# A change to a kernel

A Trainium2 kernel in raw Bass. Each change is traced through the code before it is run; then its result is given, and at the end why.

## The inputs

From the reference program:

~~~python
D_MODEL = 1024
BATCH = 1
SEQ = 1024
DEPTH = 2
N_META = 16
CONV_WIDTH = 4
NORM_EPS = 1e-6
RG_WIDTH = 2 * D_MODEL
RG_BLOCK = 256
RG_BLOCKS = RG_WIDTH // RG_BLOCK
RG_C = 8.0
DN_HEAD_DIM = 128
DN_QK_HEADS = D_MODEL // DN_HEAD_DIM
DN_V_HEADS = 2 * DN_QK_HEADS
DN_QK_WIDTH = DN_QK_HEADS * DN_HEAD_DIM
DN_V_WIDTH = DN_V_HEADS * DN_HEAD_DIM
DN_CONV_CH = 2 * DN_QK_WIDTH + DN_V_WIDTH
DN_PROJ = DN_CONV_CH + DN_V_WIDTH + 4 * DN_V_HEADS
CHUNK = 64
N_A_LAYERS = (DEPTH + 1) // 2
N_B_LAYERS = DEPTH // 2
kernel_name = "hybrid_rglru_gdn_meta_encoder"
_drawn_inputs = setup_inputs
def setup_inputs(seed: int = 0) -> dict:
    key = jax.random.key(seed)
    ks = jax.random.split(key, 16)
    nrm = jax.random.normal
    f32 = jnp.float32
    a0 = jax.random.uniform(ks[8], (N_A_LAYERS, 2, RG_WIDTH), f32, 0.9, 0.999)
    dt = jax.random.uniform(ks[13], (N_B_LAYERS, 2, DN_V_HEADS), f32, 0.001, 0.1)
    return {
        "x": nrm(ks[0], (BATCH, SEQ, D_MODEL), f32),
        "meta_tokens": nrm(ks[1], (N_META, D_MODEL), f32),
        "norm_w": 1.0 + 0.1 * nrm(ks[2], (DEPTH, 2, D_MODEL), f32),
        "rg_w_in": nrm(ks[3], (N_A_LAYERS, D_MODEL, 2 * RG_WIDTH), f32) * D_MODEL ** -0.5,
        "rg_conv_w": nrm(ks[4], (N_A_LAYERS, CONV_WIDTH, RG_WIDTH), f32) * CONV_WIDTH ** -0.5,
        "rg_conv_b": 0.01 * nrm(ks[5], (N_A_LAYERS, RG_WIDTH), f32),
        "rg_gate_w": nrm(ks[6], (N_A_LAYERS, 2, 2, RG_BLOCKS, RG_BLOCK, RG_BLOCK), f32) * RG_BLOCK ** -0.5,
        "rg_gate_b": 0.1 * nrm(ks[7], (N_A_LAYERS, 2, 2, RG_BLOCKS, RG_BLOCK), f32),
        "rg_lambda": jnp.log(a0) - jnp.log1p(-a0),
        "rg_w_out": nrm(ks[9], (N_A_LAYERS, RG_WIDTH, D_MODEL), f32) * RG_WIDTH ** -0.5,
        "dn_w_in": nrm(ks[10], (N_B_LAYERS, D_MODEL, DN_PROJ), f32) * D_MODEL ** -0.5,
        "dn_conv_w": nrm(ks[11], (N_B_LAYERS, CONV_WIDTH, DN_CONV_CH), f32) * CONV_WIDTH ** -0.5,
        "dn_a_log": jnp.log(jax.random.uniform(ks[12], (N_B_LAYERS, 2, DN_V_HEADS), f32, 1.0, 16.0)),
        "dn_dt_bias": jnp.log(jnp.expm1(dt)),
        "dn_norm_w": 1.0 + 0.1 * nrm(ks[14], (N_B_LAYERS, DN_HEAD_DIM), f32),
        "dn_w_out": nrm(ks[15], (N_B_LAYERS, DN_V_WIDTH, D_MODEL), f32) * DN_V_WIDTH ** -0.5,
    }
def setup_inputs(seed=0):
    import zlib
    import numpy as np
    out = dict(_drawn_inputs(seed))
    spreads = {}
    factors = {}
    for name, (base, spread) in spreads.items():
        noise = np.random.default_rng([zlib.crc32(name.encode()), seed]).standard_normal(out[name].shape)
        drawn = base * np.exp(spread * noise) if base else spread * noise
        out[name] = __import__('jax').numpy.asarray(drawn.astype(out[name].dtype))
    for name, factor in factors.items():
        out[name] = (out[name] * factor).astype(out[name].dtype)
    return out
~~~

## The kernel

This version passes the check below. Parts that the changes do not touch are left out, as marked.

~~~python
import math
from contextlib import ExitStack
import numpy as np
import concourse.bass as bass
from concourse import mybir
F32 = mybir.dt.float32
F32R = mybir.dt.float32r
ALU = mybir.AluOpType
ACT = mybir.ActivationFunctionType
P = 128
D = 1024
KT = D // P
SEQ, META = 1024, 16
T = SEQ + META
CH = 104
NC = T // CH
PIECES = [(0, 416), (416, 416), (832, 208)]
# ... lines 18 to 21 left out
QK_HEADS = 8
V_HEADS = 16
EPS = 1e-6
LEVELS = 7
# ... lines 26 to 29 left out
class Phase(ExitStack):
# ... lines 31 to 34 left out
    def semaphore(self, name):
        self.sems.append(self.enter_context(self.nc.semaphore(name)))
# ... lines 37 to 63 left out
    def __init__(self, sem, per=0, start=1):
        self.sem, self.per, self.start = sem, per, start
    def at(self, n, k):
        return n * self.per + (self.start + k)
# ... lines 68 to 76 left out
        ps = top.enter_context(nc.psum_tensor("ps", [P, 8, 512], F32))
        c = {
            "ident": sb(top, "ident", [P, P]),
            "ones": sb(top, "ones", [P, P]),
            "upto": sb(top, "upto", [CH, 2, CH]),
            "after": sb(top, "after", [CH, 2, CH]),
# ... lines 83 to 116 left out
def setup(nc, sb, ps, c, x, meta_tokens, norm_w, rg_conv_w, rg_conv_b, rg_gate_b, rg_lambda,
          dn_conv_w, dn_norm_w, h_dram):
    with Phase(nc) as s:
# ... lines 120 to 122 left out
        sem = lambda n: s.semaphore(n)
# ... lines 124 to 217 left out
        def _(e):
            for k in range(NC):
                e.wait_ge(row_t, k + 1)
                src = ps[:, 2 * (k % 2):2 * (k % 2) + 2, 0:4 * CH].rearrange("p a (b t) -> p a b t", t=CH)
                dst = ht[:, :, k * CH:(k + 1) * CH].rearrange("p (a b) t -> p a b t", b=4)
# ... lines 223 to 241 left out
        sem = lambda n: s.semaphore(n)
# ... lines 243 to 276 left out
def norms(nc, sb, ps, c, tag, h_dram, y_dram, post, pre, yhi, ylo, out=None):
    par = c["par"]
    with Phase(nc) as s:
        ht = sb(s, tag + "_h", [P, KT, T])
        yt = sb(s, tag + "_y", [P, KT, T]) if y_dram is not None else None
        sq = sb(s, tag + "_sq", [P, 2, T])
        rn = sb(s, tag + "_rn", [P, 2, T])
        tmp = sb(s, tag + "_tmp", [P, 2, T])
        orow = sb(s, tag + "_orow", [CH, 2, D])
        sem = lambda n: s.semaphore(tag + n)
        h_in = [sem(f"h_in{k}") for k in range(KT)]
        y_in = [sem(f"y_in{k}") for k in range(KT)]
        squared, summed, ln_done, rn_done = sem("squared"), sem("summed"), sem("ln"), sem("rn")
# ... lines 290 to 292 left out
        turned, row_done, out_done = sem("turned"), sem("row_done"), [sem("out0"), sem("out1")]
# ... lines 294 to 317 left out
        def _(e):
            for r, src in enumerate(rounds):
# ... lines 320 to 331 left out
                for i, (t0, tn) in enumerate(PIECES):
                    e.activation(rn[:, r, t0:t0 + tn], ps[:, 3 * r + i, 0:tn], ACT.Sqrt,
                                 scale=1.0 / D, bias=c["eps"][:, 0:1]).then_inc(ln_done, 1)
# ... lines 335 to 396 left out
class Weights:
# ... lines 398 to 406 left out
        self.split = s.counter(tag + "_w_split", per, 2)
# ... lines 408 to 410 left out
        for view, src in pairs:
            e.dma_start(view(self.raw[:, j % 2, :]), src).then_inc(self.loaded[j % 2].sem, 16)
    def split_unit(self, e, n, j, tile, used):
        slot = j % 2
        e.wait_ge(self.loaded[slot].sem, self.loaded[slot].at(n, 16 * sum(self.parts[slot:j + 1:2])))
        e.wait_ge(tile.sem, tile.at(n, used))
        hold(e, self.passed)
        e.tensor_copy(self.hi[:, slot, :], self.raw[:, slot, :]).then_inc(self.hi_done.sem, 1)
        e.wait_ge(self.hi_done.sem, self.hi_done.at(n, j + 1))
        e.tensor_tensor(self.lo[:, slot, :], self.raw[:, slot, :], self.hi[:, slot, :], ALU.subtract) \
            .then_inc(self.split.sem, 1)
def project(e, ps, bank, wt, blocks, moving, first=True, last=True):
    end = len(blocks) - 1
    for k, ((slot, col), (mhi, mlo)) in enumerate(zip(blocks, moving)):
        whi, wlo = wt.hi[:, slot, col:col + P], wt.lo[:, slot, col:col + P]
        for i, (t0, tn) in enumerate(PIECES):
            o = ps[:, bank + i, 0:tn]
            e.matmul(o, whi, mhi[:, t0:t0 + tn], start=(first and k == 0), stop=False)
            e.matmul(o, whi, mlo[:, t0:t0 + tn], start=False, stop=False)
            ins = e.matmul(o, wlo, mhi[:, t0:t0 + tn], start=False, stop=(last and k == end))
    return ins
def halves(ps, bank, row):
    yield ps[:, bank:bank + 2, 0:416], row[:, 0:832].rearrange("p (a t) -> p a t", a=2)
    yield ps[:, bank + 2, 0:208], row[:, 832:T]
def conv_taps(e, acc, xpad, weight, sem, n, base):
    for j in (1, 2, 3):
        e.scalar_tensor_tensor(acc, xpad[:, j:j + T], weight(j), acc, ALU.mult, ALU.add) \
            .then_inc(sem.sem, 1)
        e.wait_ge(sem.sem, sem.at(n, base + j))
def rg_loop(nc, sb, ps, c, yhi, ylo, w_in, gate_w, o_dram):
    with Phase(nc) as s:
        wt = Weights(nc, sb, s, "rg", (1, 1, 1, 1, 2, 2))
        xpad, xc = sb(s, "xpad", [P, 2, T + 4]), sb(s, "xc", [P, 2, T])
        xhi, xlo = sb(s, "xhi", [P, 2, T], F32R), sb(s, "xlo", [P, 2, T], F32R)
        zs = sb(s, "zs", [P, 2, T])
# ... lines 446 to 450 left out
        S = lambda name, per=0, start=1: s.counter("rg_" + name, per, start)
        tile = S("tile", 12, 5)
        apar_done, dpar_done, pad_done = S("apar", 5), S("dpar", 1), S("pad")
        x_out, tap0, taps = S("x_out", 4), S("tap0", 2), S("taps", 6)
        xhi_done, xlo_done = S("xhi", 2), S("xlo", 2)
        z_tanh, z_out = S("z_tanh", 4), S("z_out", 4)
# ... lines 457 to 465 left out
        def _(e):
# ... lines 467 to 473 left out
            def turn(n, first):
                for j, off in enumerate((0, P, W, W + P)):
                    wt.load(e, n, j, (lambda r: r.rearrange("p (k m) -> p k m", k=KT),
                                      cols[:, :, bass.ds(n * 256 + off, P)]))
                if not first:
                    store(n, 1)
                for d in range(2):
                    src = gate_w[0, d].rearrange("g n (t p) m -> p g (n t) m", p=P)
                    wt.load(e, n, 4 + d, *[
                        (lambda r, g=g: r.rearrange("p (g t m) -> p g t m", g=2, t=2)[:, g],
                         src[:, g, bass.ds(n * 2, 2), :]) for g in range(2)])
# ... lines 485 to 503 left out
        def _(e):
            rows = [(yhi[:, k, :], ylo[:, k, :]) for k in range(KT)]
            with e.Fori(0, RG_BLOCKS) as n:
                for j in range(4):
                    e.wait_ge(wt.split.sem, wt.split.at(n, j + 1))
                    if j < 2:
                        e.wait_ge(gate_out.sem, gate_out.at(n, 2 * j - 2))
                    else:
                        e.wait_ge(x_out.sem, x_out.at(n, 2 * j - 2))
# ... lines 513 to 515 left out
                conv = [(xhi[:, i, :], xlo[:, i, :]) for i in range(2)]
                for q in range(8):
                    d, g, t = q // 4, q // 2 % 2, q % 2
                    if q % 4 == 0:
                        e.wait_ge(wt.split.sem, wt.split.at(n, 5 + d))
                    if q < 2:
                        e.wait_ge(z_out.sem, z_out.at(n, 2 * q + 2))
                    else:
                        e.wait_ge(gate_out.sem, gate_out.at(n, 2 * q - 2))
                    project(e, ps, 3 * (q % 2), wt, [(d, g * 512 + i * 256 + t * P) for i in range(2)],
                            conv).then_inc(tile.sem, 1)
        @block.scalar
        def _(e):
# ... lines 529 to 531 left out
            with e.Fori(0, RG_BLOCKS) as n:
# ... lines 533 to 543 left out
                for t in range(2):
                    e.wait_ge(tile.sem, tile.at(n, t + 1))
                    e.wait_ge(taps.sem, taps.at(n, 0))
                    for src, dst in halves(ps, 3 * t, xpad[:, t, 1:T + 1]):
                        e.activation(dst, src, ACT.Copy).then_inc(x_out.sem, 1)
                    e.wait_ge(x_out.sem, x_out.at(n, 2 * t + 2))
# ... lines 550 to 553 left out
                for t in range(2):
                    e.wait_ge(tile.sem, tile.at(n, t + 3))
                    e.wait_ge(odone.sem, odone.at(n, 0))
                    for src, dst in halves(ps, 3 * t, zs[:, t, :]):
                        e.activation(dst, src, ACT.Tanh, scale=0.5).then_inc(z_tanh.sem, 1)
                    e.wait_ge(taps.sem, taps.at(n, 3 * t + 3))
                    e.activation(xhi[:, t, :], xc[:, t, :], ACT.Copy).then_inc(xhi_done.sem, 1)
# ... lines 561 to 589 left out
        def _(e):
            with e.Fori(0, RG_BLOCKS) as n:
# ... lines 592 to 598 left out
                for t in range(2):
                    e.wait_ge(z_tanh.sem, z_tanh.at(n, 2 * t + 2))
                    for src, dst in halves(ps, 3 * t, zs[:, t, :]):
                        e.scalar_tensor_tensor(dst, dst, 1.0, src, ALU.add, ALU.mult) \
                            .then_inc(z_out.sem, 1)
# ... lines 604 to 629 left out
def out_projection(nc, sb, ps, tag, w_out, o_dram, y_dram):
    with Phase(nc) as s:
        ohi, olo = sb(s, tag + "_ohi", [P, WT, T], F32R), sb(s, tag + "_olo", [P, WT, T], F32R)
        oraw = sb(s, tag + "_oraw", [P, 2, T])
        wt = Weights(nc, sb, s, tag, (1, 1, 1, 1))
        yo = sb(s, tag + "_yo", [P, 2, T])
        S = lambda name, per=0, start=1: s.counter(tag + "_" + name, per, start)
# ... lines 637 to 658 left out
        def _(e):
# ... lines 660 to 668 left out
            e.activation(ohi[:, WT - 1, :], oraw[:, 1, :], ACT.Copy).then_inc(hi_done.sem, 1)
            with e.Fori(0, KT // 2) as n:
                for t in range(2):
                    e.wait_ge(step.sem, step.at(n, 4))
                    e.wait_ge(stored[t].sem, stored[t].at(n, 0))
                    for src, dst in halves(ps, 3 * t, yo[:, t, :]):
                        e.activation(dst, src, ACT.Copy).then_inc(y_out.sem, 1)
# ... lines 676 to 687 left out
        def _(e):
            def turn(n, first):
                e.wait_ge(y_out.sem, y_out.at(n, 0))
                for j in range(4):
                    e.wait_ge(wt.split.sem, wt.split.at(n, j + 1))
                    for i in range(OPU):
                        k = OPU * j + i
                        if first:
                            e.wait_ge(lo_done.sem, lo_done.at(0, k + 1))
                        for t in range(2):
                            ins = project(e, ps, 3 * t, wt, [(j % 2, i * 2 * P + t * P)],
                                          [(ohi[:, k, :], olo[:, k, :])], k == 0, k == WT - 1)
                    ins.then_inc(step.sem, 1)
# ... lines 701 to 703 left out
def dn_tables(nc, sb, ps, c, t, yhi, ylo, w_in, a_log, dt_bias, rows_dram):
# ... lines 705 to 707 left out
    with Phase(nc) as s:
# ... lines 709 to 715 left out
        sem = lambda n: s.semaphore("ab_" + n)
        w_load, c_load, w_hi, w_lo, ab, act, dve = (sem(n) for n in
                                                   ("w_load", "c_load", "w_hi", "w_lo", "ab", "act", "dve"))
        sp, sums, tabs, row_t, row_out, stored, gdone = (sem(n) for n in
# ... lines 720 to 739 left out
        def _(e):
# ... lines 741 to 756 left out
            ins.then_inc(sums, 1)
# ... lines 758 to 768 left out
        def _(e):
            e.wait_ge(dve, 2)
            for k0, k1 in ((0, 8), (8, NC)):
                src = ps[0:CH, k0 // 8, 0:(k1 - k0) * AB].rearrange("p (k m) -> p k m", m=AB)
                e.activation(btok[:, k0:k1, :], src[:, :, HD:AB], ACT.Tanh, scale=0.5).then_inc(act, 1)
            e.activation(ex[:, :, :], xa[:, :, :], ACT.Abs).then_inc(act, 1)
            e.wait_ge(act, 3)
            e.activation(ex[:, :, :], ex[:, :, :], ACT.Exp, scale=-1.0).then_inc(act, 1)
# ... lines 777 to 779 left out
            e.wait_ge(sums, 1)
# ... lines 781 to 789 left out
            for i in range(2):
                e.wait_ge(row_t, i + 1)
                for b, (t0, tn) in enumerate(PIECES):
                    e.activation(rows[:, i, t0:t0 + tn], ps[0:HD, 5 + b, 0:tn], ACT.Copy).then_inc(row_out, 1)
# ... lines 794 to 820 left out
def dn_loop(nc, sb, ps, c, tabs, yhi, ylo, w_in, rows_dram, o_dram):
    PAIRS = NC // 2
    VO = 4 * P
    with Phase(nc) as s:
        wt = Weights(nc, sb, s, "dn", (1,) * 6)
        qk = sb(s, "qk", [P, 2, T])
        vo = sb(s, "vo", [P, 2, T])
        vrow, krow = sb(s, "vrow", [CH, NC, 2, P]), sb(s, "krow", [CH, NC, P])
        zs = sb(s, "dzs", [P, 2, T])
        m4 = 4 * CH
# ... lines 831 to 834 left out
        xx = wlo[:, 0:2 * m4].rearrange("p (b m i) -> p b m i", **shape)
        xt = wlo[:, 2 * m4:4 * m4].rearrange("p (b m i) -> p b m i", **shape)
# ... lines 837 to 848 left out
        sq, rn = part(P, 2, T), part(P, 2, T)
        used[0] = 0
        gm = part(CH, 2, 2, 2, CH)
        ee, lg, tb = (part(CH, 2, 4, CH) for _ in range(3))
        nh, qkt = part(CH, 4, 4, CH), part(CH, 4, 4, CH)
        qd, bring = part(P, 2, 4, CH), part(CH, 2, 4, CH)
        kt, st = part(CH, 2, 4, P), part(P, 2, 4, P)
        rr, vn = part(CH, 4, P), part(CH, 4, P)
        head = {k: sb(s, "head_" + k, [P if k == "gt" else CH, 2, NC, 2]) for k in ("g", "eg", "tail", "gt", "beta")}
        dpar = sb(s, "dn_dpar", [P, 4, 4])
        S = lambda name, per=0, start=1: s.counter("dn_" + name, per, start)
        tile = S("tile", 6, 2)
        pad_done, heads = S("pad", 1), S("heads", 5)
# ... lines 862 to 876 stand in the diff
        scaled, gated = S("scaled", 2), S("gated", 2)
        o_out = [S("o_out0", 16, 16), S("o_out1", 16, 16)]
        block = s.block()
        par = c["par"]
        chunk = lambda st_, d: (st_ if d == 0 else NC - 1 - st_)
# ... lines 882 to 885 left out
        dsts = (qk[:, 0, :], qk[:, 1, :], vo[:, 0, :], vo[:, 1, :])
        def nth(st_, i, k):
            return st_ // 2 * 2 * k + 2 * i + st_ % 2 + 1
        def schedule(e, n, pre, first, level, state):
            for p in range(-1, PAIRS + 1):
                for l in range(LEVELS + 1):
                    if 0 <= p < PAIRS:
# ... lines 893 to 903 left out
        def _(e):
            cols = w_in[0].rearrange("(k p) m -> p k m", p=P)
            rows = [rows_dram[i].rearrange("(d h) t -> d h t", d=2) for i in range(2)]
            def load(n, j):
                wt.load(e, n, j, (lambda r: r.rearrange("p (k m) -> p k m", k=KT),
                                  cols[:, :, bass.ds(n * MUL[j] + OFF[j], P)]))
            def rows_of(n, i, ring, sems, free, per, st_):
                b = st_ % 2
                if st_ < 2:
                    e.wait_ge(normed.sem, normed.at(n, 2))
                else:
                    e.wait_ge(free.sem, free.at(n, per * (st_ - 1)))
                hold(e, s.passed)
                for d in range(2):
                    src = rows[i][d][bass.ds(n * 2, 2), cs(st_, d)]
                    e.dma_start(ring[:, b, 2 * d:2 * d + 2, :],
                                src.partition_broadcast(P if i == 0 else CH)).then_inc(sems[b].sem, 16)
            def turn(n, last):
                for j in range(2, 6):
                    load(n, j)
                for st_ in (0, 1):
                    rows_of(n, 1, bring, b_in, nt_done, 2, st_)
                for p in range(PAIRS):
                    for st_ in (2 * p, 2 * p + 1):
                        rows_of(n, 0, qd, c_in, om, 1, st_)
                    if p + 1 < PAIRS:
                        for st_ in (2 * p + 2, 2 * p + 3):
                            rows_of(n, 1, bring, b_in, nt_done, 2, st_)
                if not last:
                    load(n + 1, 0), load(n + 1, 1)
                for r in range(2):
                    e.wait_ge(gated.sem, gated.at(n, r + 1))
                    hold(e, s.passed)
                    e.dma_start(o_dram.rearrange("a p t -> p a t")[:, bass.ds(n * 2 + r, 1), :],
                                vo[:, r:r + 1, :]).then_inc(o_out[r].sem, 16)
            load(0, 0), load(0, 1)
            with e.Fori(0, QK_HEADS - 1) as n:
                turn(n, False)
            turn(QK_HEADS - 1, True)
            for r in range(2):
                e.wait_ge(o_out[r].sem, o_out[r].at(QK_HEADS, 0))
        @block.gpsimd
# ... lines 946 to 957 stand in the diff
                hold(e, s.passed)
                e.memset(st[:, 0, :, :], 0.0).then_inc(s_init.sem, 1)
                eye = c["ident"][0:CH, 0:CH].unsqueeze(1).to_broadcast([CH, 4, CH])
                def pre(st_, l):
                    b, q4 = st_ % 2, st_ % 4
                    if l == 0:
                        if st_ >= 2:
                            e.wait_ge(dmat.sem, dmat.at(n, st_ - 1))
                        e.tensor_tensor(D4(lg[:, b, :, :]),
# ... lines 967 to 973 stand in the diff
                    e.tensor_tensor(nh[:, q4, :, :], nh[:, q4, :, :], bring[:, b, :, :], ALU.mult) \
                        .then_inc(nt_done.sem, 1)
                    e.wait_ge(nt_done.sem, nt_done.at(n, 2 * st_ + 1))
                    if st_ >= 4:
                        e.wait_ge(pm.sem, pm.at(n, nth(st_ - 4, 6, 8)))
                    e.tensor_tensor(nhr[:, q4, :, :], nh[:, q4, :, :], eye, ALU.add).then_inc(nt_done.sem, 1)
                    e.wait_ge(nt_done.sem, nt_done.at(n, 2 * st_ + 2))
                    if st_ >= 2:
                        e.wait_ge(xtm.sem, xtm.at(n, nth(st_ - 2, 0, 7)))
# ... lines 983 to 988 left out
                def state(st_, piece):
# ... lines 990 to 992 left out
                    e.wait_ge(c_in[b].sem, c_in[b].at(n, 32 * (st_ // 2 + 1)))
                    if st_ >= 2:
                        e.wait_ge(sm.sem, sm.at(n, st_ - 1))
                    for d in range(2):
                        ins = e.tensor_tensor(qd[:, b, 2 * d:2 * d + 2, :], qd[:, b, 2 * d:2 * d + 2, :],
                                              qk[:, 1, cs(st_, d)].unsqueeze(1).to_broadcast([P, 2, CH]),
                                              ALU.mult)
                    ins.then_inc(qd_done.sem, 1)
                    for d in range(2):
                        ins = e.tensor_tensor(kt[:, b, 2 * d:2 * d + 2, :],
                                              krow[:, chunk(st_, d), :].unsqueeze(1).to_broadcast([CH, 2, P]),
                                              head["tail"][:, d, st_, :].unsqueeze(2).to_broadcast([CH, 2, P]),
# ... lines 1005 to 1072 stand in the diff
                        e.wait_ge(xev.sem, xev.at(n, nth(st_, l - 2, 6)))
                    for m in range(4):
                        o = ps[0:CH, 2 * b, m * CH:(m + 1) * CH]
                        if l < LEVELS:
                            rhs = ident_r[:, 0, :] if l == 0 else xx[:, b, m, :]
                            ins = e.matmul(o, nhr[:, q4, m, :], rhs, start=True, stop=True)
                        else:
                            e.matmul(o, nh[:, q4, m, :], xx[:, b, m, :].bitcast(F32), start=True, stop=False)
                            ins = e.matmul(o, ident_r[:, 1, :], xx[:, b, m, :], start=False, stop=True)
                    ins.then_inc(pm.sem, 1)
                def level(st_, l):
# ... lines 1084 to 1086 left out
                    xt_ = (xt1 if l == 1 else xt)[:, b]
                    e.wait_ge(pev.sem, pev.at(n, nth(st_, l, 8)))
                    if l == 1:
                        e.wait_ge(x1t_done.sem, x1t_done.at(n, st_ + 1))
# ... lines 1091 to 1097 stand in the diff
                                           pp[:, b, m, :], start=True, stop=True)
                        ins.then_inc(xm.sem, 1)
                    for m in range(4):
                        o = ps[0:CH, 2 * b + 1, m * CH:(m + 1) * CH]
                        if l == LEVELS:
                            e.matmul(o, ident_r[:, 0, :], xt_[:, m, :], start=True, stop=False)
                        ins = e.matmul(o, pp[:, b, m, :], xt_[:, m, :], start=(l < LEVELS), stop=True)
                    ins.then_inc(xtm.sem, 1)
                def state(st_, piece):
                    b, q4 = st_ % 2, st_ % 4
                    if piece == 0:
                        if st_ == 0:
                            e.wait_ge(s_init.sem, s_init.at(n, 1))
                            e.wait_ge(row_done.sem, row_done.at(n, 8))
                        else:
                            e.wait_ge(snew.sem, snew.at(n, st_))
# ... lines 1114 to 1118 left out
                    elif piece == 1:
                        e.wait_ge(r_done.sem, r_done.at(n, st_ + 1))
                        e.wait_ge(tb_done.sem, tb_done.at(n, st_ + 1))
                        for m in range(4):
                            ins = e.matmul(ps[0:CH, 7, m * P:(m + 1) * P], tb[:, b, m, :], rr[:, m, :],
                                           start=True, stop=True)
                        ins.then_inc(vm.sem, 1)
                    else:
# ... lines 1127 to 1134 left out
                        for m in range(4):
                            o = ps[:, 6, m * CH:(m + 1) * CH]
                            e.matmul(o, st[:, b, m, :], qd[:, b, m, :], start=True, stop=False)
# ... lines 1138 to 1150 stand in the diff
                e.wait_ge(pad_done.sem, pad_done.at(n, 1))
                def copy_in(j):
                    e.wait_ge(tile.sem, tile.at(n, j + 1))
                    if j >= 2:
                        e.wait_ge(taps.sem, taps.at(n, 3 * (j - 1)))
                    for src, dst in halves(ps, 3 * (j % 2), xpad[:, j % 2, 1:T + 1]):
                        e.activation(dst, src, ACT.Copy).then_inc(x_out.sem, 1)
                    e.wait_ge(x_out.sem, x_out.at(n, 2 * j + 2))
                    e.wait_ge(heads.sem, heads.at(n, 5))
                    if j >= 2:
                        e.wait_ge(o_out[j - 2].sem, o_out[j - 2].at(n, 0))
                    e.activation(dsts[j], xpad[:, j % 2, 0:T], ACT.Copy, scale=dpar[:, 0, j:j + 1]) \
                        .then_inc(tap0.sem, 1)
                def tanh(j):
                    e.wait_ge(taps.sem, taps.at(n, 3 * j + 3))
                    if j >= 2:
                        e.wait_ge(silu.sem, silu.at(n, j - 1))
# ... lines 1168 to 1174 stand in the diff
                    if g < 5:
                        dst = vrow[:, 2 * g:2 * g + 2, :, :].rearrange("p a b m -> p (a b m)")
                        e.activation(dst, ps[0:CH, 6 + g % 2, :], ACT.Copy, scale=0.5) \
                            .then_inc(row_done.sem, 1)
                    else:
                        k0, k1 = 4 * (g - 5), min(4 * (g - 4), NC)
# ... lines 1181 to 1221 stand in the diff
                        e.activation(vn[:, :, :], ps[0:CH, 7, :], ACT.Copy).then_inc(vn_done.sem, 1)
                schedule(e, n, pre, lambda *_: None, level, state)
                e.wait_ge(oacc.sem, oacc.at(n, 2 * NC))
                e.wait_ge(snew.sem, snew.at(n, NC))
# ... lines 1226 to 1232 stand in the diff
        @block.vector
        def _(e):
            with e.Fori(0, QK_HEADS) as n:
# ... lines 1236 to 1247 left out
                def conv(j):
                    e.wait_ge(tap0.sem, tap0.at(n, j + 1))
                    conv_taps(e, dsts[j], xpad[:, j % 2, :], lambda i: dpar[:, i, j:j + 1], taps, n, 3 * j)
                def silu_of(j):
                    e.wait_ge(th_done.sem, th_done.at(n, j + 1))
                    e.scalar_tensor_tensor(dsts[j], tht[:, j % 2, :], 1.0, dsts[j], ALU.add, ALU.mult) \
# ... lines 1254 to 1274 stand in the diff
                            e.wait_ge(pm.sem, pm.at(n, nth(st_ - 4, 7, 8)))
                        e.tensor_tensor(D4(nh[:, st_ % 4, :, :]),
                                        gm[:, b, :, 0, :].unsqueeze(2).to_broadcast([CH, 2, 2, CH]),
                                        D4(ee[:, b, :, :]), ALU.mult).then_inc(nb_done.sem, 1)
                    elif l == 6:
                        if st_ >= 4:
                            e.wait_ge(om.sem, om.at(n, st_ - 3))
# ... lines 1282 to 1287 stand in the diff
                    if l == 0 and st_ >= 2:
                        e.wait_ge(tb_done.sem, tb_done.at(n, st_ - 1))
                    P4 = ps[0:CH, 2 * b, 0:m4].rearrange("p (m i) -> p m i", m=4)
                    if l == LEVELS:
                        e.tensor_tensor(pp[:, b, :, :], P4,
                                        c["ident"][0:CH, 0:CH].unsqueeze(1).to_broadcast([CH, 4, CH]),
                                        ALU.add).then_inc(pev.sem, 1)
                        return
                    dst = (xx if l == 0 else pp)[:, b, :, :]
                    e.tensor_tensor(D4(dst), D4(P4),
                                    c["level_mask"][:, l, :, 0:CH].unsqueeze(2).to_broadcast([CH, 2, 2, CH]),
# ... lines 1299 to 1307 stand in the diff
                    if st_ >= 2:
                        e.wait_ge(vm.sem, vm.at(n, st_ - 1))
                    e.tensor_tensor(D4(tb[:, b, :, :]),
                                    D4(ps[0:CH, 2 * b + 1, 0:m4].rearrange("p (m i) -> p m i", m=4)),
                                    head["beta"][:, :, st_, :].unsqueeze(3).to_broadcast([CH, 2, 2, CH]),
                                    ALU.mult).then_inc(tb_done.sem, 1)
                def state(st_, piece):
                    b = st_ % 2
                    if piece == 0:
# ... lines 1317 to 1319 left out
                        else:
                            e.wait_ge(row_done.sem, row_done.at(n, 8))
# ... lines 1322 to 1327 left out
                    elif piece == 2:
# ... lines 1329 to 1331 left out
                        else:
                            e.wait_ge(snew.sem, snew.at(n, st_))
# ... lines 1334 to 1338 left out
                        ins.then_inc(snew.sem, 1)
                        e.wait_ge(om.sem, om.at(n, st_ + 1))
                        if st_ >= 5:
                            e.wait_ge(oacc.sem, oacc.at(n, 2 * st_))
                        for d in range(2):
                            src = ps[:, 6, d * 2 * CH:(d + 1) * 2 * CH].rearrange("p (r i) -> p r i", r=2)
                            dst = vo[:, :, cs(st_, d)]
                            if st_ < PAIRS:
                                e.tensor_copy(dst, src).then_inc(oacc.sem, 1)
                            else:
                                e.tensor_tensor(dst, dst, src, ALU.add).then_inc(oacc.sem, 1)
                schedule(e, n, pre, first, level, state)
                for i in range(2):
                    e.wait_ge(rn_done.sem, rn_done.at(n, i + 3))
# ... lines 1353 to 1355 left out
                    e.tensor_tensor(vo[:, i, :], vo[:, i, :], zs[:, i, :], ALU.mult).then_inc(gated.sem, 1)
# ... lines 1357 to 1372 left out
~~~

## The check

Each version is built for the chip and then run in the instruction-level simulator with its race detector on. The run must end, and the outputs must be finite and agree with the reference within bounds. A version can fail by a data race, a semaphore race, a deadlock, NaN or inf, wrong values, a read of memory that it has not written, or a refusal by the build. The simulator fills memory that was never written with NaN and refuses most reads of bytes that still belong to an earlier tile.

## Change 1, to the kernel above

~~~diff
--- before.py
+++ after.py
@@ -862,15 +862,14 @@
         ident_r, eye_done = sb(s, "ident_r", [CH, 2, CH], F32R), S("eye")
         x_out, tap0, taps, th_done, silu = S("x_out", 8), S("tap0", 4), S("taps", 12), S("th", 4), S("silu", 4)
         z_tanh, z_out = S("z_tanh", 4), S("z_out", 4)
-        sq_done, ssum, ln_done, rn_done, normed = S("sq", 4), S("ssum", 4), S("ln", 8), S("rn", 4), S("normed", 2)
+        sq_done, ssum, ln_done, rn_done, normed = S("sq", 4), S("ssum", 4), S("ln", 8, 3), S("rn", 4), S("normed", 2)
         turned, row_done = S("turned", 8), S("row_done", 8)
         b_in, c_in = [S(f"b_in{i}", 32 * PAIRS, 16) for i in (0, 1)], [S(f"c_in{i}", 32 * PAIRS, 16) for i in (0, 1)]
         lg_done, gram, dmat, gm_done, e_done = S("lg", NC), S("gram", NC), S("dmat", NC), S("gm", NC), S("e", NC)
         nb_done, nt_done, x1t_done, qkt_done = S("nb", NC), S("nt", 2 * NC), S("x1t", NC), S("qkt", NC)
         pm, pev = S("pm", (LEVELS + 1) * NC), S("pev", (LEVELS + 1) * NC)
         xm, xev = S("xm", 6 * NC), S("xev", 6 * NC)
-        xtm, tb_done = S("xtm", 7 * NC), S("tb", NC)
-        xtev = [S(f"xtev{b}", 6 * PAIRS) for b in (0, 1)]
+        xtm, xtev, tb_done = S("xtm", 7 * NC), S("xtev", 6 * NC), S("tb", NC)
         qd_done, kt_done, s_init = S("qd", NC), S("kt", NC), S("s_init", 1)
         ksm, r_done, vm, vn_done = S("ksm", NC), S("r", NC), S("vm", NC), S("vn", NC)
         om, sm, oacc, snew = S("om", NC), S("sm", NC), S("oacc", 2 * NC), S("snew", NC)
@@ -946,12 +945,14 @@
         def _(e):
             e.tensor_copy(ident_r[:, 0, :], c["ident"][0:CH, 0:CH])
             e.tensor_scalar(ident_r[:, 1, :], c["ident"][0:CH, 0:CH], -1.0, None, ALU.mult).then_inc(eye_done.sem, 1)
-            with e.Fori(0, QK_HEADS) as n:
+            def split(n, j):
+                wt.split_unit(e, n, j, tile, j - 1)
+            def turn(n, last):
                 e.wait_ge(gated.sem, gated.at(n, 0))
                 hold(e, s.passed)
                 e.memset(xpad[:, :, 0:1], 0.0)
                 e.memset(xpad[:, :, T + 1:T + 4], 0.0).then_inc(pad_done.sem, 1)
-                for j in range(6):
+                for j in range(2, 6):
                     wt.split_unit(e, n, j, tile, j - 1)
                 e.wait_ge(normed.sem, normed.at(n, 2))
                 e.wait_ge(heads.sem, heads.at(n, 5))
@@ -967,7 +968,7 @@
                                         c["after"][:, :, :].unsqueeze(2).to_broadcast([CH, 2, 2, CH]),
                                         head["g"][:, :, st_, :].unsqueeze(3).to_broadcast([CH, 2, 2, CH]),
                                         ALU.mult).then_inc(lg_done.sem, 1)
-                    if l != 5:
+                    if l != 2 + 2 * b:
                         return
                     e.wait_ge(nb_done.sem, nb_done.at(n, st_ + 1))
                     e.wait_ge(b_in[b].sem, b_in[b].at(n, 32 * (st_ // 2 + 1)))
@@ -1005,68 +1006,87 @@
                                               ALU.mult)
                     ins.then_inc(kt_done.sem, 1)
                 schedule(e, n, pre, lambda *_: None, lambda *_: None, state)
+                if not last:
+                    e.wait_ge(tb_done.sem, tb_done.at(n, NC))
+                    split(n + 1, 0), split(n + 1, 1)
+            split(0, 0), split(0, 1)
+            with e.Fori(0, QK_HEADS - 1) as n:
+                turn(n, False)
+            turn(QK_HEADS - 1, True)
         @block.tensor
         def _(e):
             moving = [(yhi[:, k, :], ylo[:, k, :]) for k in range(KT)]
             e.wait_ge(eye_done.sem, eye_done.at(0, 1))
             with e.Fori(0, QK_HEADS) as n:
-                for j in range(6):
+                def unit(j, bank):
                     e.wait_ge(wt.split.sem, wt.split.at(n, j + 1))
-                    if j < 2:
-                        e.wait_ge(ln_done.sem, ln_done.at(n, 0))
-                    elif j < 6:
-                        e.wait_ge(x_out.sem, x_out.at(n, 2 * j - 2))
-                    project(e, ps, 3 * (j % 2), wt, [(j % 2, k * P) for k in range(KT)], moving) \
+                    project(e, ps, bank, wt, [(j % 2, k * P) for k in range(KT)], moving) \
                         .then_inc(tile.sem, 1)
-                for g in range(5):
-                    if g == 0:
-                        e.wait_ge(silu.sem, silu.at(n, 4))
-                        e.wait_ge(snew.sem, snew.at(n, 0))
-                    elif g >= 2:
+                def sums(i, bank, square):
+                    e.wait_ge(sq_done.sem, sq_done.at(n, square + 1))
+                    for b, (t0, tn) in enumerate(PIECES):
+                        ins = e.matmul(ps[:, bank + b, 0:tn], c["ones"][:, :], sq[:, i, t0:t0 + tn],
+                                       start=True, stop=True)
+                    ins.then_inc(ssum.sem, 1)
+                def by_tokens(g):
+                    if g >= 2:
                         e.wait_ge(row_done.sem, row_done.at(n, g - 1))
                     for i in range(4):
-                        k = 2 * g + i // 2
-                        ins = e.transpose(ps[0:CH, 6 + g % 2, i * P:(i + 1) * P],
-                                          vo[:, i % 2, k * CH:(k + 1) * CH], c["ident"][:, :])
+                        k = 2 * g + i // 2 if g < 5 else 4 * (g - 5) + i
+                        if k < NC:
+                            src = vo[:, i % 2, k * CH:(k + 1) * CH] if g < 5 else qk[:, 0, k * CH:(k + 1) * CH]
+                            ins = e.transpose(ps[0:CH, 6 + g % 2, i * P:(i + 1) * P], src, c["ident"][:, :])
                     ins.then_inc(turned.sem, 1)
-                for i in range(2):
-                    e.wait_ge(sq_done.sem, sq_done.at(n, i + 1))
-                    e.wait_ge(z_out.sem, z_out.at(n, 2 * i + 2))
-                    for b, (t0, tn) in enumerate(PIECES):
-                        ins = e.matmul(ps[:, 3 * i + b, 0:tn], c["ones"][:, :], sq[:, i, t0:t0 + tn],
-                                       start=True, stop=True)
-                    ins.then_inc(ssum.sem, 1)
+                e.wait_ge(ln_done.sem, ln_done.at(n, -2))
+                unit(0, 0)
+                e.wait_ge(ln_done.sem, ln_done.at(n, 0))
+                unit(1, 3)
+                for j in (2, 3):
+                    e.wait_ge(x_out.sem, x_out.at(n, 2 * j - 2))
+                    unit(j, 3 * (j % 2))
+                e.wait_ge(x_out.sem, x_out.at(n, 6))
+                sums(0, 0, 0)
+                e.wait_ge(x_out.sem, x_out.at(n, 8))
+                unit(4, 3)
+                e.wait_ge(ln_done.sem, ln_done.at(n, 2))
+                sums(1, 0, 1)
+                e.wait_ge(silu.sem, silu.at(n, 4))
+                e.wait_ge(snew.sem, snew.at(n, 0))
+                for g in range(5):
+                    by_tokens(g)
+                e.wait_ge(normed.sem, normed.at(n, 1))
                 for g in range(5, 8):
-                    e.wait_ge(normed.sem, normed.at(n, 1))
-                    e.wait_ge(row_done.sem, row_done.at(n, g - 1))
-                    for k in range(4 * (g - 5), min(4 * (g - 4), NC)):
-                        ins = e.transpose(ps[0:CH, 6 + g % 2, (k % 4) * P:(k % 4 + 1) * P],
-                                          qk[:, 0, k * CH:(k + 1) * CH], c["ident"][:, :])
-                    ins.then_inc(turned.sem, 1)
+                    by_tokens(g)
                 def pre(st_, l):
                     b = st_ % 2
-                    if l == 1:
+                    if l == 0:
                         if st_ < 2:
                             e.wait_ge(normed.sem, normed.at(n, 2))
+                            e.wait_ge(z_out.sem, z_out.at(n, 2))
                         else:
                             e.wait_ge(e_done.sem, e_done.at(n, st_ - 1))
                         for d in range(2):
                             ins = e.matmul(ps[0:CH, 4 + b, d * 2 * CH:(d + 1) * 2 * CH], qk[:, 0, cs(st_, d)],
                                            qk[:, :, cs(st_, d)], start=True, stop=True)
                         ins.then_inc(gram.sem, 1)
-                    elif l == 3:
+                    elif l == 1:
                         e.wait_ge(lg_done.sem, lg_done.at(n, st_ + 1))
                         e.wait_ge(gm_done.sem, gm_done.at(n, st_ + 1))
                         for m in range(4):
                             ins = e.matmul(ps[0:CH, 4 + b, m * CH:(m + 1) * CH], lg[:, b, m, :],
                                            c["upto"][:, m // 2, :], start=True, stop=True)
                         ins.then_inc(dmat.sem, 1)
+                        if st_ == 1:
+                            e.wait_ge(ln_done.sem, ln_done.at(n, 4))
+                            unit(5, 0)
                 def first(st_, l):
                     b, q4 = st_ % 2, st_ % 4
                     if l == 0:
                         e.wait_ge(nt_done.sem, nt_done.at(n, 2 * st_ + 2))
                         if st_ >= 2:
                             e.wait_ge(pev.sem, pev.at(n, nth(st_ - 2, 7, 8)))
+                        else:
+                            e.wait_ge(z_out.sem, z_out.at(n, 4))
                     elif l == 1:
                         e.wait_ge(pev.sem, pev.at(n, nth(st_, 0, 8)))
                     else:
@@ -1091,7 +1111,7 @@
                         if st_ >= 2:
                             e.wait_ge(tb_done.sem, tb_done.at(n, st_ - 1))
                     else:
-                        e.wait_ge(xtev[b].sem, xtev[b].at(n, 6 * (st_ // 2) + l - 1))
+                        e.wait_ge(xtev.sem, xtev.at(n, nth(st_, l - 2, 6)))
                     if l < LEVELS:
                         for m in range(4):
                             ins = e.matmul(ps[0:CH, 2 * b, m * CH:(m + 1) * CH], xt_[:, m, :],
@@ -1138,13 +1158,8 @@
                             ins = e.matmul(o, vn[:, m, :], qkt[:, q4, m, :], start=False, stop=True)
                         ins.then_inc(om.sem, 1)
                 schedule(e, n, pre, first, level, state)
-                for i in range(2):
-                    e.wait_ge(sq_done.sem, sq_done.at(n, i + 3))
-                    e.wait_ge(tb_done.sem, tb_done.at(n, NC))
-                    for b, (t0, tn) in enumerate(PIECES):
-                        ins = e.matmul(ps[:, 3 * i + b, 0:tn], c["ones"][:, :], sq[:, i, t0:t0 + tn],
-                                       start=True, stop=True)
-                    ins.then_inc(ssum.sem, 1)
+                e.wait_ge(tb_done.sem, tb_done.at(n, NC))
+                sums(0, 0, 2), sums(1, 3, 3)
         @block.scalar
         def _(e):
             with e.Fori(0, QK_HEADS) as n:
@@ -1168,7 +1183,7 @@
                     e.activation(tht[:, j % 2, :], dsts[j], ACT.Tanh, scale=0.5).then_inc(th_done.sem, 1)
                 def z(i):
                     e.wait_ge(tile.sem, tile.at(n, i + 5))
-                    for src, dst in halves(ps, 3 * i, zs[:, i, :]):
+                    for src, dst in halves(ps, 3 - 3 * i, zs[:, i, :]):
                         e.activation(dst, src, ACT.Tanh, scale=0.5).then_inc(z_tanh.sem, 1)
                 def turn_out(g):
                     e.wait_ge(turned.sem, turned.at(n, g + 1))
@@ -1181,41 +1196,42 @@
                         dst = krow[:, k0:k1, :].rearrange("p a m -> p (a m)")
                         e.activation(dst, ps[0:CH, 6 + g % 2, 0:(k1 - k0) * P], ACT.Copy) \
                             .then_inc(row_done.sem, 1)
-                def inverse_norm(i, base, **kw):
+                def log_sums(i, bank, base, **kw):
                     e.wait_ge(ssum.sem, ssum.at(n, base + i + 1))
-                    for src, dst in halves(ps, 3 * i, rn[:, i, :]):
+                    for src, dst in halves(ps, bank, rn[:, i, :]):
                         e.activation(dst, src, ACT.Ln, bias=c["eps"][:, 0:1], **kw).then_inc(ln_done.sem, 1)
-                copy_in(0), copy_in(1), tanh(0), copy_in(2), tanh(1), copy_in(3), tanh(2), z(0), tanh(3), z(1)
-                for i in range(2):
+                def square(i):
                     e.wait_ge(silu.sem, silu.at(n, i + 1))
                     e.activation(sq[:, i, :], qk[:, i, :], ACT.Square, scale=0.5).then_inc(sq_done.sem, 1)
-                for g in range(5):
-                    turn_out(g)
-                for i in range(2):
-                    inverse_norm(i, 0)
-                e.wait_ge(ln_done.sem, ln_done.at(n, 4))
-                for i in range(2):
+                def inverse_norm(i):
+                    log_sums(i, 0, 0)
+                    e.wait_ge(ln_done.sem, ln_done.at(n, 2 * i + 2))
                     e.activation(rn[:, i, :], rn[:, i, :], ACT.Exp, scale=-0.5,
                                  bias=c["q_bias" if i else "k_bias"][:, 0:1]).then_inc(rn_done.sem, 1)
-                for g in range(5, 8):
+                copy_in(0), copy_in(1), tanh(0), copy_in(2), tanh(1), square(0), copy_in(3), square(1)
+                tanh(2), tanh(3), inverse_norm(0), z(0), inverse_norm(1)
+                for g in range(8):
                     turn_out(g)
                 def pre(st_, l):
                     b = st_ % 2
-                    if l == 3:
+                    if l == 1:
                         e.wait_ge(dmat.sem, dmat.at(n, st_ + 1))
                         if st_ >= 2:
                             e.wait_ge(qkt_done.sem, qkt_done.at(n, st_ - 1))
                         e.activation(ee[:, b, :, :], ps[0:CH, 4 + b, 0:m4], ACT.Exp).then_inc(e_done.sem, 1)
+                        if st_ == 1:
+                            z(1)
                 def level(st_, l):
-                    b = st_ % 2
-                    if not 1 <= l < LEVELS:
+                    if not 1 <= l < LEVELS or st_ % 2 == 0:
                         return
-                    e.wait_ge(xm.sem, xm.at(n, nth(st_, l - 1, 6)))
-                    e.activation(xx[:, b, :, :], ps[0:CH, 2 * b, 0:m4], ACT.Copy).then_inc(xev.sem, 1)
-                    if b == 0:
+                    for st_ in (st_ - 1, st_):
+                        e.wait_ge(xm.sem, xm.at(n, nth(st_, l - 1, 6)))
+                        e.activation(xx[:, st_ % 2, :, :], ps[0:CH, 2 * (st_ % 2), 0:m4], ACT.Copy) \
+                            .then_inc(xev.sem, 1)
+                    for st_ in (st_ - 1, st_):
                         e.wait_ge(xtm.sem, xtm.at(n, nth(st_, l - 1, 7)))
-                        e.activation(xt[:, b, :, :], ps[0:CH, 2 * b + 1, 0:m4], ACT.Copy) \
-                            .then_inc(xtev[0].sem, 1)
+                        e.activation(xt[:, st_ % 2, :, :], ps[0:CH, 2 * (st_ % 2) + 1, 0:m4], ACT.Copy) \
+                            .then_inc(xtev.sem, 1)
                 def state(st_, piece):
                     if piece == 1:
                         e.wait_ge(vm.sem, vm.at(n, st_ + 1))
@@ -1226,7 +1242,7 @@
                 for i in range(2):
                     e.activation(sq[:, i, :], vo[:, i, :], ACT.Square).then_inc(sq_done.sem, 1)
                 for i in range(2):
-                    inverse_norm(i, 2, scale=1.0 / P)
+                    log_sums(i, 3 * i, 2, scale=1.0 / P)
                 e.wait_ge(ln_done.sem, ln_done.at(n, 8))
                 for i in range(2):
                     e.activation(rn[:, i, :], rn[:, i, :], ACT.Exp, scale=-0.5).then_inc(rn_done.sem, 1)
@@ -1254,21 +1270,23 @@
                         .then_inc(silu.sem, 1)
                 def z(i):
                     e.wait_ge(z_tanh.sem, z_tanh.at(n, 2 * i + 2))
-                    for src, dst in halves(ps, 3 * i, zs[:, i, :]):
+                    for src, dst in halves(ps, 3 - 3 * i, zs[:, i, :]):
                         e.scalar_tensor_tensor(dst, dst, 1.0, src, ALU.add, ALU.mult).then_inc(z_out.sem, 1)
-                conv(0), conv(1), silu_of(0), conv(2), silu_of(1), conv(3), silu_of(2), z(0), silu_of(3), z(1)
+                conv(0), conv(1), silu_of(0), conv(2), silu_of(1), conv(3), silu_of(2), silu_of(3)
                 for i in range(2):
                     e.wait_ge(rn_done.sem, rn_done.at(n, i + 1))
                     e.tensor_tensor(qk[:, i, :], qk[:, i, :], rn[:, i, :], ALU.mult).then_inc(normed.sem, 1)
+                    if i == 0:
+                        z(0)
                 e.wait_ge(normed.sem, normed.at(n, 2))
                 def pre(st_, l):
                     b = st_ % 2
-                    if l == 1:
+                    if l == 0:
                         e.wait_ge(gram.sem, gram.at(n, st_ + 1))
                         e.tensor_tensor(gm[:, b].rearrange("p d k i -> p (d k i)"), ps[0:CH, 4 + b, 0:m4],
                                         c["gram_mask"][:, :, :, :].rearrange("p d k i -> p (d k i)"), ALU.mult) \
                             .then_inc(gm_done.sem, 1)
-                    elif l == 4:
+                    elif l == 2:
                         e.wait_ge(e_done.sem, e_done.at(n, st_ + 1))
                         e.wait_ge(gm_done.sem, gm_done.at(n, st_ + 1))
                         if st_ >= 4:
@@ -1282,6 +1300,8 @@
                         e.tensor_tensor(D4(qkt[:, st_ % 4, :, :]),
                                         gm[:, b, :, 1, :].unsqueeze(2).to_broadcast([CH, 2, 2, CH]),
                                         D4(ee[:, b, :, :]), ALU.mult).then_inc(qkt_done.sem, 1)
+                        if st_ == 1:
+                            z(1)
                 def first(st_, l):
                     b = st_ % 2
                     e.wait_ge(pm.sem, pm.at(n, nth(st_, l, 8)))
@@ -1299,9 +1319,6 @@
                                     ALU.mult).then_inc(pev.sem, 1)
                 def level(st_, l):
                     b = st_ % 2
-                    if b == 1 and 1 <= l < LEVELS:
-                        e.wait_ge(xtm.sem, xtm.at(n, nth(st_, l - 1, 7)))
-                        e.tensor_copy(xt[:, b, :, :], ps[0:CH, 2 * b + 1, 0:m4]).then_inc(xtev[1].sem, 1)
                     if l < LEVELS:
                         return
                     e.wait_ge(xtm.sem, xtm.at(n, nth(st_, 6, 7)))
~~~

### Trace

1. Hunks in order.
- Counters: `ln_done` starts at 3; two `xtev` become one with 6*NC.
- GpSimd: splits 0 and 1 of head n+1 go to the end of turn n after `tb_done.at(n, NC)`; loop peeled into `turn`.
- GpSimd `pre`: `l != 5` becomes `l != 2 + 2 * b`.
- Tensor: `unit`, `sums`, `by_tokens`; unit 4 to banks 3-5, unit 5 to banks 0-2 inside `pre(1, 1)`; both early sums in banks 0-2; gram at l 0, dmat at l 1.
- Tensor `level`: waits the merged `xtev`. Tail: sums 0 at bank 0, sums 1 at bank 3.
- Scalar: z bank 3-3i, squares earlier, `log_sums`, `e` at l 1, z(1) there, xx and xt copies for both steps of a pair.
- Vector: z(0) between the two `normed`, gm at l 0, nb at l 2, z(1) after qkt (l 6, st_ 1); its xt copy removed.

2. Counter `ln_done`. `at` is n*8+3+k. At n=0, `at(0,-2)`=1 passes. At n=1, `at(1,-2)`=9 = 3+6, six Ln instructions: four early, two from `log_sums(0, 0, 2)`. Unit 0 may overwrite banks 0-2. `at(1,0)`=11 is all eight, releasing banks 3-5 for `unit(1, 3)`. Scalar is strict FIFO, so the count names the right instructions.

3. Head of a turn, banks. Unit 2 (bank 0) waits x_out 2, unit 3 (bank 3) waits 4. `sums(0,0,0)` waits 6, the copies of unit 2. `unit(4, 3)` waits 8. `sums(1,0,1)` waits ln 2; `unit(5,0)` waits ln 4. Scalar z(0) reads bank 3, z(1) bank 0; Vector likewise. Every reuse has its reader's count.

4. Does the new scalar order close a cycle? Scalar: square(0) needs silu 1, square(1) silu 2. Vector reaches silu_of(1) after conv(2), fed by copy_in(2), already issued. conv(3) needs tap0 4 from copy_in(3), which stands before square(1). inverse_norm(0) needs ssum 1; z(0) needs tile 5; inverse_norm(1) needs ssum 2, and PE issues in that order. No cycle. The definition lines of `xpad` and `tht` are left out, so their placement against `sq` cannot be checked.

5. Banks 4 and 5 in `pre`. Gram 0 and 1 wait `normed` 2 and z_out 2, so Vector's z(0) has read unit 4. For st_ 2, e_done 1 covers the last read of bank 4. Bank 0 in `first(0, 0)` waits z_out 4, after Vector z(1). Closed by that `else` branch.

6. Unit 5 reads `wt.lo` slot 1 (columns 1024-2047) late, and `xt` covers columns 832-1663. xt and xx are written only after `first`, hence after z_out 4. What `wt.hi` is shared with is left out. At the tail, `tb_done` NC follows the last xtm, so `split(n + 1, 0)` overwrites xx and xt after their last reads. Its tile wait, `at(n+1,-1)`, is five of six units; satisfied.

7. Merged `xtev`. `nth(st_, i, 6)` counts pair by pair, level by level, even then odd. Scalar emits xt for st_-1 then st_ at each level: counts 1,2 for l=1, 3,4 for l=2, up to 12 for pair 0. PE at l=2, st_ 0 waits nth(0,0,6)=1; at st_ 1 waits 2. Scalar copies at l wait xm and xtm of level l, which PE issues before l+1 work waits on them. Orders agree.

8. GpSimd `pre` now waits earlier, at l=2 for even steps. What feeds it? `b_in[b].at(n, 32 * (st_ // 2 + 1))`. For st_ 4 this is 96 above the start: three steps' rows. The sync queue issues: bring 0,1; then p=0: qd 0,1, bring 2,3; then p=1: qd 2,3, bring 4,5. `rows_of(n, 0, qd, c_in, om, 1, st_)` for st_ 3 waits `om.at(n, 2)`, the output matmuls of steps 0 and 1. So bring 4 is not even issued until step 1's `om`.

9. Who produces `om` 2? PE state(1, 2), multiplying `qd[:, 1]`. That slot is scaled by GpSimd's `state(1, ...)`, which raises qd_done 2. The tail p=PAIRS of `range(-1, PAIRS + 1)`, and `pre` of the first pair running at p=-1, indicate that states 0 and 1 run during p=1, the same p as `pre(4, ...)`. Thus GpSimd must pass its state work of step 1 before it blocks in `pre(4, ...)`.

10. Before the change the block was at l=5. With three pieces per step and eight values of l, step 0's pieces come first (`snew` chains step 1 to step 0), and step 1's piece 0 would fall about l=3 or 4: ahead of 5, behind 2. The dispatching lines of `schedule` are left out, so the exact l is not printed; only a layout with step 1's GpSimd piece by l=2 escapes.

11. Follow p=1 under that layout. GpSimd at l=2 waits b_in[0] for step 4. Sync waits om 2. PE state(1,2) waits for qd of step 1. GpSimd would raise qd_done 2 only after the wait it is in. The ring has no other producer: gram, lg and dmat of steps 4 and 5 are at l 0 and 1 and do not help. Steps 2 and 3 at p=0 escape, since qd 0 and 1 wait only `normed`.

12. Other moved GpSimd waits: xtm nth(st_-2, 0, 7) is level 1 of the same p, before l=2. nb_done comes from Vector at l=2 and needs e_done from l=1. The odd step at l=4 needs the same `om` 2 and would be satisfied if step 1's piece comes before it. Only the even step is exposed.

13. Weighing: bank, Ln and xtev counts hold on the printed lines. The fault met first is the cycle GpSimd `pre(4, 2)` → sync `om` 2 → PE state(1, 2) → GpSimd state(1). It would stop every schedule in head 0 once p=1 is reached. The uncertainty is the unseen placement of the state pieces. The forecast is a deadlock.

Verdict before the run: it deadlocks (chance of passing: 36 in 100).

### Result

The version deadlocked.

~~~text
DeadlockException: Deadlock detected!
simulate(): machine quiescent with 23 timeline(s) still parked — deadlock:
  Core 0: SP waits for PE, PE waits for PL, PL waits for SP.
  The program has branches, so an instruction said to be still to come may never run.
  Core 0: SP is stuck at I-3725 (EventSemaphore, just before kernel.py:918): dn_om (Sem131) is 2 and must be >= 3. PE I-5648 (Matmult, kernel.py:1158) adds 1 on each pass of its loop, and PE is stuck in that loop at I-5775; 9 more instructions would add to it.
  Core 0: PE is stuck at I-5775 (Matmult, kernel.py:1150): dn_kt (Sem137) is 2 and must be >= 3. PL I-4215 (TensorTensor, kernel.py:1003) adds 1 on each pass of its loop, and PL is stuck in that loop at I-4222; 19 more instructions would add to it.
  Core 0: PL is stuck at I-4222 (TensorTensor, kernel.py:975): dn_
~~~

## Trying a fix

Steps 8 and 11 found this cycle. SP's `dn_om` 2 of 3 is the wait of `qd` step 3; PE's `dn_kt` 2 of 3 means step 1's `kt`, beside the `qd` named there. PL's line is cut after `dn_`; line 975 follows the `b_in` wait.

~~~diff
--- before.py
+++ after.py
@@ -924,9 +924,9 @@
                     rows_of(n, 1, bring, b_in, nt_done, 2, st_)
                 for p in range(PAIRS):
-                    for st_ in (2 * p, 2 * p + 1):
-                        rows_of(n, 0, qd, c_in, om, 1, st_)
                     if p + 1 < PAIRS:
                         for st_ in (2 * p + 2, 2 * p + 3):
                             rows_of(n, 1, bring, b_in, nt_done, 2, st_)
+                    for st_ in (2 * p, 2 * p + 1):
+                        rows_of(n, 0, qd, c_in, om, 1, st_)
                 if not last:
                     load(n + 1, 0), load(n + 1, 1)
~~~

The `bring` rows of steps 4 and 5 now wait only `nt_done` 6 and 8, from steps 2 and 3, and no longer stand behind `om` 2. Each ring keeps its counts and slot releases, and the early GpSimd `pre` stays. The `qd` rows now follow those `nt_done` waits, which likely belong to the preceding pass. The left-out lines of `schedule` and a later fault, unseen behind the stop in head 0, remain the risk. Chance of passing: 80 in 100.

The patched version passed the check.

The run confirms that the new SP order ends the deadlock and that the check finds no later fault behind it; the patched version was not run on a chip. It cures the fault and keeps GpSimd's early `pre`. It gives up some freedom: `qd` rows 0 and 1 waited only `normed`, and now also follow `nt_done` 2 and 4. The pass placement of the `nt_done` increments was a guess, marked "likely", since the deciding lines of `schedule` are left out.

## Why change 1 failed

An in-order queue makes each DMA depend on every wait issued before it. GpSimd's early wait therefore took in the waits on `om` ahead of `bring` 4, though the wait of `bring` itself asks only for `nt_done`. At l=5 the state work of step 1 likely came first and protected these lines; the `schedule` lines are left out.

In the cycle that the message names the waits can never be met, and the Trainium skill's page on debugging hangs lists unsatisfiable semaphore waits as a cause of hangs, so a chip would stall too (not run).

The trace in hindsight. The forecast was right. Steps 8 to 11 decided it.



Step 6 says "xt and xx are written only after `first`"; Vector's `first` at l 0 itself writes `xx`. Its matmul still waits `z_out.at(n, 4)`, so the closure holds.

Steps 9, 10 and 12 rested on left-out lines of `schedule`; "about l=3 or 4" was a guess. The result settles that step 1's GpSimd state work had not finished before the block.

To carry over. When a wait on one engine moves earlier in a shared schedule, follow its producer's in-order queue: every wait issued ahead of the needed DMA or instruction must be satisfiable without work that the waiting engine does later.
